# A change to a kernel

A Trainium2 kernel in raw Bass. Each change is traced through the code before it is run; then its result is given, and at the end why.

## The inputs

From the reference program:

~~~python
D_MODEL = 1024
BATCH = 1
SEQ = 256
DEPTH = 2
CHUNK = 128
N_SGU_GROUPS = 8
SGU_WIDTH = D_MODEL
SGU_GROUP = SGU_WIDTH // N_SGU_GROUPS
DIFF_HEAD_DIM = 64
N_DIFF_HEADS = D_MODEL // (2 * DIFF_HEAD_DIM)
DIFF_QK_WIDTH = N_DIFF_HEADS * 2 * DIFF_HEAD_DIM
DIFF_V_WIDTH = N_DIFF_HEADS * 2 * DIFF_HEAD_DIM
Q_BLOCK = 128
ROPE_THETA = 10000.0
N_BRANCH = 2
IN_WIDTH = 2 * SGU_WIDTH + 2 * DIFF_QK_WIDTH + DIFF_V_WIDTH + N_BRANCH * D_MODEL
SPLITS = [SGU_WIDTH, 2 * SGU_WIDTH, 2 * SGU_WIDTH + DIFF_QK_WIDTH,
          2 * SGU_WIDTH + 2 * DIFF_QK_WIDTH,
          2 * SGU_WIDTH + 2 * DIFF_QK_WIDTH + DIFF_V_WIDTH]
D_FF = 2816
ALPHA = (2.0 * DEPTH) ** 0.25
BETA = (8.0 * DEPTH) ** -0.25
LN_EPS = 1e-5
CHUNK_2 = 64
HEAD_DIM = 64
NORM_EPS = 1e-6
D_RWKV = D_MODEL // 2
N_RWKV_HEADS = D_RWKV // HEAD_DIM
D_CONV = D_MODEL // 2
CONV_WIDTH = 31
LORA_DECAY = 64
LORA_ICLR = 64
LORA_GATE = 128
GN_EPS = 1e-5 * HEAD_DIM
CONV_LN_EPS = 1e-5
N_C_LAYERS = DEPTH // 2
def setup_inputs(seed=0):
    out = dict(first_inputs(seed))
    for name, value in second_inputs(seed + 1).items():
        if name != "x":
            out[name + "_2"] = value
    return out
def setup_inputs(seed=0):
    import zlib
    import numpy as np
    out = dict(_drawn_inputs(seed))
    spreads = {}
    factors = {'gate_b': 8.0,
     'sgu_ln_g': 8.0,
     'sgu_ln_b': 8.0,
     'sgu_b': 8.0,
     'diff_ln_g': 8.0,
     'a_lnx_g_2': 4.812,
     'a_lnx_b_2': 3.525,
     'b_ln_g_2': 3.396,
     'b_ln_b_2': 3.613,
     'c_q_norm_g_2': 7.673,
     'c_k_norm_g_2': 8.0}
    for name, (base, spread) in spreads.items():
        noise = np.random.default_rng([zlib.crc32(name.encode()), seed]).standard_normal(out[name].shape)
        drawn = base * np.exp(spread * noise) if base else spread * noise
        out[name] = __import__('jax').numpy.asarray(drawn.astype(out[name].dtype))
    for name, factor in factors.items():
        out[name] = (out[name] * factor).astype(out[name].dtype)
    return out
~~~

## The kernel

This version passes the check below. Parts that the changes do not touch are left out, as marked.

~~~python
import math
from contextlib import ExitStack, contextmanager
import numpy as np
import concourse.bass as bass
import concourse.mybir as mybir
P = 128
T = 256
TB = T // P
D = 1024
KT = D // P
FF = 2816
STEP = 256
STEPS = FF // STEP
DEPTH = 2
HALF = 512
SLOTS = 6
UNIT = 2048
# ... lines 18 to 22 left out
HD = 64
# ... lines 24 to 37 left out
class Counts:
    def __init__(self, engine, held):
        self.engine, self.held, self.loops = engine, held, []
        self.seen = {n: 1 for n in STARTED}
    def so_far(self, name):
        v = self.seen.get(name, 0)
        for i, per_pass in self.loops:
            if per_pass.get(name, 0):
                v = i * per_pass[name] + v
        return v
    def count(self, name, k=1):
        self.seen[name] = self.seen.get(name, 0) + k
    def next(self, name, k=1):
        self.count(name, k)
        return self.so_far(name)
    def hold(self):
        self.engine.sem_inc(self.held, 1)
    @contextmanager
    def loop(self, n, which):
        per_pass = PER_PASS.get(which, {})
        before = dict(self.seen)
# ... lines 59 to 80 left out
def program(nc, a, out):
# ... lines 82 to 93 left out
    wf = [sb(f"wf{s}", [P, UNIT])[:, :] for s in range(4)]
    wh = [sb(f"wh{s}", [P, UNIT], f32r)[:, :] for s in range(4)]
    wl = [sb(f"wl{s}", [P, UNIT], f32r)[:, :] for s in range(4)]
# ... lines 97 to 103 left out
    hTh = [sb("hTh", [P, 2, T], f32r)]
    hTl = [sb("hTl", [P, 2, T], f32r)]
    assert nc.sbuf_base == hT_at + 2 * 4 * 2 * T
    hid = sb("hid", [P, TB, STEP])
    sil = sb("sil", [P, TB, STEP])
    gains = sb("gains", [P, 2, D])
    ident = sb("ident", [P, P])
    mhalf = sb("mhalf", [P, P + 1])
    scale = mhalf[:, P:P + 1]
# ... lines 113 to 116 left out
    ssq = sb("ssq", [P, 4])
    bank = [ctx.enter_context(nc.psum_tensor(f"bank{i}", [P, HALF], f32)) for i in range(8)]
# ... lines 119 to 131 left out
    for s, (f_at, h_at, l_at) in enumerate(((4096, 6144, 8192), (0, 10240, 12288)), 4):
        wf.append(part(f_at, UNIT))
        wh.append(over(f"wh{s}", h_at, UNIT)[:, :])
        wl.append(over(f"wl{s}", l_at, UNIT)[:, :])
    hTh.append(over("hTh1", 2048, 2, T))
    hTl.append(over("hTl1", 2560, 2, T))
# ... lines 138 to 146 left out
    rope1 = hid[:, :, :].rearrange("p b n -> p (b n)")
    rope2 = sil[:, :, :].rearrange("p b n -> p (b n)")
    qh, kh = ([t[:, w, :] for t in (hid, sil)] for w in range(2))
# ... lines 150 to 159 left out
    cs = part(14344, 2, TB, HD)
    tri = part(14600, P)
    lam_t = part(14728, 4, HD)
    lam_c = part(14984, 4)
    laminit = part(14988, DEPTH, 2)
    dgain = part(14992, P)
    negm_f, identb_f = part(15120, P), part(15248, 64)
    negm_wide, identb = negm_f.bitcast(bf16), identb_f.bitcast(bf16)
    negm = negm_wide[:, P:T]
# ... lines 169 to 175 stand in the diff
    new("tr", "xt_hi", "xt_ready", "x_ready", "gen0", "gen1")
    new("var", "rstd", "gains_ld", "dve", "act", "pool")
    new("sgu_ld", "v_ready", "sgw_tr", "sgw_ready", "sgu_mm", "ha_ready")
    new("rope", "rope_tr", "qk_ready")
    new("s_ready0", "s_ready1", "smax", "e_ready", "a_ready", "a_tr", "aT_ready", "o_ready", "o_out")
    new("o_sq", "hb_ready", "gate_on", "m_ready", "lam_e", "lam_s", "qh_ready", "out_st")
    new("sq", "x_new", "done", "head_var", "head_rstd", "c_ld", "sel_ready", "fsq", "fabs", "fln", "cumT_ready", "eT1_tr", "eT1_ready")
    new("mu_ld", "ab_ld", "late_ld", "q_ready", "prev0_ld", "prev1_ld", "lmix", "lora_ready", "lora_tr", "loraT_ready", "ups_mm", "za_ready")
    new("sag_ready", "g_ready", "cum_mm", "exp_ready", "tot_mm", "tot_ready", "kk_ready", "kk_sq", "k_new", "ab_ready", "rk_ready")
    new("cw_tr", "cw_ready", "glu_ready", "glu_tr", "gluT_ready", "conv_done", "convT", "conv_n", "yb_ready", "v_in")
    new("rows_tr", "rows_ready", "gram_mm", "gram_ready", "n_ready", "turned", "z_mm", "zp_ready", "d_mm", "d_ready", "dt_mm", "dt_ready")
    new("w_mm", "w_ready", "u_mm", "u_ready", "s_mm", "state_in", "y_mm", "yc_ready", "yc_sq", "ya_ready")
    new("made", "tap", "tap0", "tap_in", "rk_made", "bonus_done", "post_made")
    SEM = {n: ctx.enter_context(nc.semaphore(n)) for n in names}
# ... lines 190 to 227 left out
    lora_up = hid[:, :, :].rearrange("p b n -> p (b n)")
# ... lines 229 to 241 left out
    N_t, D_t, DT_t, Z_t = ([wf[s][:, g * HALF:(g + 1) * HALF].rearrange("p (a t) -> p a t", a=4) for g in range(4)]
# ... lines 243 to 262 left out
    cumh, cuml = hTh[0][0:FOX, 0, :], hTl[0][0:FOX, 0, :]
# ... lines 264 to 266 left out
    fabs = hid.rearrange("p b n -> p (b n)")[0:FOX, 0:T]
# ... lines 268 to 270 left out
    selr = wh[5][0:FOX, :].rearrange("p (a t) -> p a t", a=FOX)
    fsq = (rope1, rope2)
    @block.sync
    def _(sp):
        c = Counts(sp, SEM["held"])
        def load(s, *pieces):
            sp.wait_ge(SEM[f"lo{s}"], c.so_far(f"lo{s}"))
            c.count(f"lo{s}")
            for dst, src in pieces:
                sp.dma_start(dst, src).then_inc(SEM[f"ld{s}"], 16)
        def rows(w):
            return w.rearrange("(k p) n -> p k n", p=P)
        def up_unit(w1, w3, j, s, h):
            dst = wf[s].rearrange("p (k n) -> p k n", k=4)
            load(s, *((dst[:, :, m * STEP:(m + 1) * STEP],
                       rows(w)[:, 4 * h:4 * h + 4, ds(j * STEP, STEP)]) for m, w in enumerate((w1, w3))))
        def up(w1, w3, j, s):
            for h in range(2):
                up_unit(w1, w3, j, s + h, h)
        def down(w2, j, s=2):
            load(s, (wf[s].rearrange("p (k n) -> p k n", k=2), rows(w2[ds(j * STEP, STEP), :])))
        def half_panel(w, col, s, h):
            load(s, (wf[s].rearrange("p (k n) -> p k n", k=4), rows(w)[:, 4 * h:4 * h + 4, ds(col, HALF)]))
# ... lines 294 to 316 stand in the diff
            panel(w_in, 13 * HALF, 1)
            panel(w_br[0], HALF, 1)
            for p in range(2):
                panel(w_br[1], p * HALF, p)
            sp.wait_ge(SEM["hb_ready"], c.next("hb_ready", TB))
            up_unit(w1[1], w3[1], 0, 4, 0)
            for p in range(2):
                panel(w_out, p * HALF, p)
            up_unit(w1[1], w3[1], 0, 5, 1)
            ffn(w1[1], w3[1], w2[1], True)
        w1, w3, w2 = a["ffn_w_gate_2"], a["ffn_w_up_2"], a["ffn_w_down_2"]
        ffn(w1[0, 0], w3[0, 0], w2[0, 0])
# ... lines 329 to 332 left out
        load(0, (wf[0].rearrange("p (k n) -> p k n", k=KT), rows(wa)[:, :, 2560:2816]))
# ... lines 334 to 342 left out
        sp.wait_ge(SEM["y_mm"], c.next("y_mm", TB))
        ffn(w1[0, 1], w3[0, 1], w2[0, 1])
        ffn(w1[1, 0], w3[1, 0], w2[1, 0])
# ... lines 346 to 349 left out
        load(4, (wf[4][:, 0:KT * FOX].rearrange("p (k n) -> p k n", k=KT), rows(wc)[:, :, 4 * D:4 * D + FOX]))
# ... lines 351 to 354 left out
        sp.wait_ge(SEM["hb_ready"], c.next("hb_ready", 2 * TB))
        ffn(w1[1, 1], w3[1, 1], w2[1, 1])
        for b in range(TB):
            sp.wait_ge(SEM["done"], c.next("done"))
            sp.dma_start(out[0].rearrange("(b p) n -> p b n", p=P)[:, b, :], x[:, b, :]).then_inc(SEM["out_st"], 16)
        sp.wait_ge(SEM["out_st"], c.next("out_st", 16 * TB))
    @block.gpsimd
    def _(pool):
        c = Counts(pool, SEM["held"])
# ... lines 364 to 366 left out
        def power(dst, src, n, got, to):
            pool.wait_ge(SEM[got], c.next(got))
            pool.tensor_tensor(dst, src, mhalf[:, 0:n], ALU.pow).then_inc(SEM[to], 1)
        def norm(b):
            power(rstd[:, b:b + 1], ve[:, b:b + 1], 1, "var", "rstd")
        def pre_norm(b):
            power(rstd[:, b:b + 1], ve[:, b:b + 1], 1, "pre_var", "pre_rstd")
        def new_x():
            pool.wait_ge(SEM["x_ready"], c.next("x_ready", TB))
        def layer_norm(l, i):
# ... lines 377 to 383 stand in the diff
            gb = a["gate_b"][l]
            gains_load(gb[0:1, :], gb[1:2, :])
            pool.wait_ge(SEM["used5"], c.next("used5", 2))
            for dst, src in ((sgu_gb[:, 0, :], bcast_row(a["sgu_ln_g"][l:l + 1, :], D)),
                             (sgu_gb[:, 1, :], bcast_row(a["sgu_ln_b"][l:l + 1, :], D)),
                             (sgu_w, a["sgu_w"][l].rearrange("g t r -> t g r")),
                             (sgu_bT, a["sgu_b"][l].rearrange("g t -> t g")),
                             (part(14728, 256), bcast_row(a["lam"][l:l + 1].rearrange("a k n -> a (k n)"), 256)),
                             (dgain, bcast_row(a["diff_ln_g"][l:l + 1, :], P))):
                pool.dma_start(dst, src).then_inc(SEM["sgu_ld"], 16)
            for b in range(TB):
                norm(b)
# ... lines 396 to 399 left out
            c.count("used5")
# ... lines 401 to 403 left out
            for b in range(TB):
                norm(b)
# ... lines 406 to 410 left out
        def two_norms(l, post, pre_l, pre):
            gains_load(g2[l, post:post + 1, :], g2[pre_l, pre:pre + 1, :])
            for b in range(TB):
                norm(b)
# ... lines 415 to 421 left out
        for dst, src in ((mu_lora, bcast_row(mu[0:1, 1536:1792], LORA)), (mu_k, bcast_row(mu[0:1, RW:2 * RW], RW)),
                         (decay_base, bcast_row(a["a_decay_base_2"], RW))):
            pool.dma_start(dst, src).then_inc(SEM["mu_ld"], 16)
        two_norms(0, 1, 0, 2)
        pool.dma_start(gflat[:, 0:1538], a["c_masks"]).then_inc(SEM["ab_ld"], 16)
        pool.wait_ge(SEM["used5"], c.next("used5", 2))
# ... lines 428 to 430 left out
        for dst, src in ((lora_up[0:64, :], a["a_decay_up_2"][0]),
                         (lora_up[64:128, :], a["a_iclr_up_2"][0])):
            pool.dma_start(dst, src).then_inc(SEM["ab_ld"], 16)
        pool.wait_ge(SEM["pool"], c.next("pool"))
        def shift(dst, src, got):
            pool.wait_ge(SEM["q_ready"], c.next("q_ready"))
            pool.dma_start(dst[1:P, :, :], src[0:P - 1, :, :]).then_inc(SEM[got], 16)
            pool.dma_start(dst[0:1, 1, :], src[P - 1:P, 0, :]).then_inc(SEM[got], 16)
        shift(lora_p, lora_q, "prev0_ld")
        for dst, src in ((gate_up, a["a_gate_up_2"][0]), (k_a, bcast_row(a["a_k_a_2"], RW)),
                         (iclr_base, bcast_row(a["a_iclr_base_2"], RW))):
            pool.dma_start(dst, src).then_inc(SEM["ab_ld"], 16)
        shift(kp, kq, "prev1_ld")
        for dst, src in ((convw_rows[0:31, :], a["b_conv_w_2"][0]), (convw_rows[31:32, :], a["b_conv_b_2"]),
                         (mu_r, bcast_row(mu[0:1, 0:RW], RW))):
            pool.dma_start(dst, src).then_inc(SEM["ab_ld"], 16)
# ... lines 447 to 451 left out
        for dst, src in ((r_k, bcast_row(a["a_r_k_2"].rearrange("o h n -> o (h n)"), RW)),
                         (conv_g, bcast_row(a["b_ln_g_2"], RW)), (conv_b, bcast_row(a["b_ln_b_2"], RW)),
                         (lnx_g, bcast_row(a["a_lnx_g_2"], RW)), (lnx_b, bcast_row(a["a_lnx_b_2"], RW))):
            pool.dma_start(dst, src).then_inc(SEM["late_ld"], 16)
        shift(kp, kq, "prev0_ld")
        shift(kp, kq, "prev1_ld")
        def product(dst, s0, s1, op=ALU.mult):
            pool.tensor_tensor(dst, s0, s1, op).then_inc(SEM["made"], 1)
# ... lines 460 to 481 left out
        for b in range(TB):
            norm(b)
# ... lines 484 to 492 left out
        for dst, src in loads:
            pool.dma_start(dst, src).then_inc(SEM["c_ld"], 16)
# ... lines 495 to 498 left out
        pool.wait_ge(SEM["used5"], c.next("used5", 3))
# ... lines 500 to 508 left out
        for b in range(TB):
            norm(b)
    @block.scalar
    def _(act):
        c = Counts(act, SEM["held"])
        def prep(s, dmas=1):
            act.wait_ge(SEM[f"ld{s}"], c.next(f"ld{s}", 16 * dmas))
            act.wait_ge(SEM[f"used{s}"], c.so_far(f"used{s}"))
            c.count(f"used{s}")
            act.activation(wh[s], wf[s], ACT.Copy).then_inc(SEM[f"hi{s}"], 1)
        def take_x(b, banks=(6, 7)):
            for r in range(2):
                act.wait_ge(SEM["tr"], c.next("tr"))
                act.activation(xTh[:, 4 * r:4 * r + 4, b * P:(b + 1) * P],
                               bank[banks[r]][:, :].rearrange("p (k t) -> p k t", k=4), ACT.Copy).then_inc(SEM["xt_hi"], 1)
        def silu(b, bk):
            act.activation(sil[:, b, :], bank[bk][:, 0:STEP], ACT.Silu).then_inc(SEM["h_silu"], 1)
        def first_up(b, bk):
            act.wait_ge(SEM["up"], c.next("up"))
            silu(b, bk)
        def take_hidden(b, i):
            act.wait_ge(SEM["ht_tr"], c.next("ht_tr"))
            act.activation(hTh[i][:, :, b * P:(b + 1) * P],
                           bank[6][:, :].rearrange("p (k t) -> p k t", k=2)[:, :, b * P:(b + 1) * P], ACT.Copy)\
               .then_inc(SEM["ht_hi"], 1)
        def square_sum(b):
            if b == 0:
                act.wait_ge(SEM["half"], c.next("half"))
            else:
                act.wait_ge(SEM["used3"], c.so_far("used3"))
            for h in range(2):
                act.activation(y[:, b, h * HALF:(h + 1) * HALF], bank[2 * b + h][:, :], ACT.Square,
                               accum_out=ssq[:, 2 * b + h:2 * b + h + 1]).then_inc(SEM["sq"], 1)
        def new_square_sum(b):
# ... lines 543 to 549 stand in the diff
            prep(2)
            if before[1]:
                new_square_sum(1)
            first_up(0, 4)
            take_hidden(0, 1)
            first_up(0, 5)
            take_x(1)
            take_hidden(0, 0)
            act.wait_ge(SEM["used5"], c.so_far("used5"))
            silu(1, 4)
            take_hidden(1, 1)
            prep(0, 2)
            act.wait_ge(SEM["used1"], c.so_far("used1"))
            silu(1, 5)
# ... lines 564 to 569 stand in the diff
                act.wait_ge(SEM["used1"], c.so_far("used1"))
                for b in range(TB):
                    silu(b, 4 + b)
                prep(1, 2)
                act.wait_ge(SEM["ht_tr"], c.next("ht_tr"))
                act.activation(hTh[0][:, :, :], bank[6][:, :].rearrange("p (k t) -> p k t", k=2), ACT.Copy)\
                   .then_inc(SEM["ht_hi"], 1)
                prep(2)
            if after:
                lead, norm = after
                prep(4, lead)
            first_up(0, 4)
            take_hidden(0, 1)
            if after:
                prep(5, lead)
            if not after or norm[0]:
                square_sum(0)
            else:
                c.count("half")
            if after:
                prep(0, lead)
                if norm[1]:
                    new_square_sum(0)
            act.wait_ge(SEM["used1"], c.so_far("used1"))
            silu(1, 5)
            take_hidden(1, 1)
            if after:
                take_x(0, (4, 7))
        def into_mixer(norm):
            if norm[0]:
                square_sum(1)
            prep(1)
            if norm[1]:
                new_square_sum(1)
            prep(2)
            take_x(1)
            prep(3)
        def out_of_mixer(norm):
            if norm[0]:
                square_sum(0)
            else:
                c.count("half")
            prep(0, 2)
            if norm[1]:
                new_square_sum(0)
            take_x(0)
        def evac(s, at, fn):
            act.wait_ge(SEM[f"used{s}"], c.so_far(f"used{s}"))
            for b in range(TB):
                ins = fn(b, bank[2 * b + at][:, :])
            ins.then_inc(SEM[f"gen{at}"], 1)
            c.count(f"gen{at}")
# ... lines 622 to 637 stand in the diff
            evac(5, 1, to_uv(0, 0))
            evac(1, 0, to_uv(0, 1))
            preps(0)
            evac(3, 1, to_uv(1, 0))
            preps(1)
            evac(1, 0, to_uv(1, 1))
            preps(0)
            act.wait_ge(SEM["lam_s"], c.next("lam_s"))
            act.activation(lam_c[:, 0:2], lam_c[:, 0:2], ACT.Exp).then_inc(SEM["lam_e"], 1)
            def take_panel(n):
                for b in range(TB):
                    act.wait_ge(SEM["rope_tr"], c.next("rope_tr"))
                    act.activation(qkT[:, n // 2, 4 * (n % 2):4 * (n % 2) + 4, b * P:(b + 1) * P],
                                   bank[6 + b][:, :].rearrange("p (h t) -> p h t", h=4), ACT.Copy,
# ... lines 652 to 657 left out
            evac(3, 1, lambda b, t: act.activation(val[:, b, 0:HALF], t, ACT.Copy))
            take_panel(3)
            preps(1)
            evac(1, 0, lambda b, t: act.activation(val[:, b, HALF:D], t, ACT.Copy))
# ... lines 662 to 670 left out
            def take_turned():
                act.wait_ge(SEM["a_tr"], c.next("a_tr"))
                act.activation(aT, bank[6][:, 0:384].rearrange("p (k t) -> p k t", k=3), ACT.Copy).then_inc(SEM["aT_ready"], 1)
            def take_output(h):
# ... lines 675 to 680 left out
                act.activation(y[:, :, h * P:(h + 1) * P], bank[7][:, 0:T].rearrange("p (b e) -> p b e", b=TB), ACT.Copy)\
                   .then_inc(SEM["o_out"], 1)
                c.count("o_out")
            for h, s in enumerate((2, 3, 0, 1, 2, 3, 2, 3)):
# ... lines 685 to 688 left out
                if h == 6:
                    take_x(0, (1, 3))
                if h:
                    take_output(h - 1)
            take_x(1, (4, 5))
# ... lines 694 to 701 left out
            take_x(0)
            preps(1)
            take_x(1)
# ... lines 705 to 717 left out
        act.wait_ge(SEM["used5"], c.so_far("used5"))
# ... lines 719 to 731 left out
        act.activation(loraT, bank[4][:, :].rearrange("p (w t) -> p w t", w=2), ACT.Copy).then_inc(SEM["loraT_ready"], 1)
# ... lines 733 to 738 left out
        act.activation(convw, bank[5][:, 0:P].rearrange("p (c j) -> p c j", c=4), ACT.Copy).then_inc(SEM["cw_ready"], 1)
        prep(2)
        def lora_out(b):
# ... lines 742 to 745 left out
            act.activation(g_t[:, b, :], bank[4][:, :], ACT.Copy).then_inc(SEM["g_ready"], 1)
# ... lines 747 to 762 left out
        for b in range(TB):
            act.wait_ge(SEM["glu_tr"], c.next("glu_tr"))
            act.activation(gluT[:, :, CONV - 1 + b * P:CONV - 1 + (b + 1) * P],
                           bank[6 + b][:, :].rearrange("p (c t) -> p c t", c=4), ACT.Copy).then_inc(SEM["gluT_ready"], 1)
# ... lines 767 to 770 left out
        def take_rows(g, w):
            act.wait_ge(SEM["rows_tr"], c.next("rows_tr"))
            q = 2 * (g % 2)
            act.activation(rows_T[g // 2][:, q:q + 2, w:4:2, :],
                           bank[4 + g][:, :].rearrange("p (q w t) -> p q w t", q=2, w=2), ACT.Copy).then_inc(SEM["rows_ready"], 1)
        def copied(dst, g, at, got, to):
            act.wait_ge(SEM[got], c.next(got))
            act.activation(dst[g], bank[at + g % 2][:, :].rearrange("p (a t) -> p a t", a=4), ACT.Copy).then_inc(SEM[to], 1)
        def taken(dst, b, bk, got, to):
            act.wait_ge(SEM[got], c.next(got))
            act.activation(dst[:, b, :], bank[bk][:, :], ACT.Copy).then_inc(SEM[to], 1)
# ... lines 782 to 805 left out
        def silu_conv(b):
            act.wait_ge(SEM["conv_n"], c.next("conv_n"))
            act.activation(y_conv[:, b, :], y_conv[:, b, :], ACT.Silu).then_inc(SEM["yb_ready"], 1)
# ... lines 809 to 825 left out
        def norm_in(s, at, half, squares=fsq):
# ... lines 827 to 831 left out
            for b in range(TB):
                act.activation(squares[b], y[:, b, half * HALF:(half + 1) * HALF], ACT.Square).then_inc(SEM["fsq"], 1)
        def take_heads(w, half, banks=(6, 7)):
# ... lines 835 to 861 left out
        act.wait_ge(SEM["ld4"], c.next("ld4", 16))
        act.wait_ge(SEM["used4"], c.so_far("used4"))
        c.count("used4")
        act.activation(wh[4][:, 0:KT * FOX], wf[4][:, 0:KT * FOX], ACT.Copy).then_inc(SEM["hi4"], 1)
# ... lines 866 to 919 left out
    def _(dve):
        c = Counts(dve, SEM["held"])
        def low(s):
            dve.wait_ge(SEM[f"hi{s}"], c.next(f"hi{s}"))
            c.count(f"used{s}")
            c.count(f"lo{s}")
            dve.tensor_tensor(wl[s], wf[s], wh[s].bitcast(f32), ALU.subtract).then_inc(SEM[f"lo{s}"], 1)
# ... lines 927 to 932 left out
        def take_x(b, banks=(6, 7)):
            for r in range(2):
                dve.wait_ge(SEM["xt_hi"], c.next("xt_hi"))
                at = slice(4 * r, 4 * r + 4), slice(b * P, (b + 1) * P)
                dve.tensor_tensor(xTl[:, at[0], at[1]], bank[banks[r]][:, :].rearrange("p (k t) -> p k t", k=4),
                                  xTh[:, at[0], at[1]].bitcast(f32), ALU.subtract).then_inc(SEM["xt_ready"], 1)
        def gated(b, bk, half):
            dve.wait_ge(SEM["h_silu"], c.next("h_silu"))
            return dve.scalar_tensor_tensor(hid[:, b, :], sil[:, b, :], half, bank[bk][:, STEP:2 * STEP], ALU.mult, ALU.mult)
        def take_hidden(b, i):
            dve.wait_ge(SEM["ht_hi"], c.next("ht_hi"))
            at = slice(b * P, (b + 1) * P)
            dve.tensor_tensor(hTl[i][:, :, at], bank[6][:, :].rearrange("p (k t) -> p k t", k=2)[:, :, at],
                              hTh[i][:, :, at].bitcast(f32), ALU.subtract).then_inc(SEM["ht_ready"], 1)
        def summed(b):
            if b == 0:
                dve.wait_ge(SEM["half"], c.next("half"))
# ... lines 950 to 958 left out
        def normalise(dst, src, gb, b, to):
            settle(dve.scalar_tensor_tensor(src[:, b, :], src[:, b, :], mv[:, b, 0:1], gb[:, 0, :], ALU.subtract, ALU.mult))
            dve.wait_ge(SEM["rstd"], c.next("rstd"))
            dve.scalar_tensor_tensor(dst[:, b, :], src[:, b, :], rstd[:, b:b + 1], gb[:, 1, :], ALU.mult, ALU.add)\
# ... lines 963 to 966 left out
        def pre_var(b):
            dve.wait_ge(SEM["sq"], c.next("sq"))
            dve.tensor_scalar(ve[:, b:b + 1], ssq[:, 2 * b:2 * b + 1], 1.0 / D, RMS_EPS, ALU.mult, ALU.add)\
               .then_inc(SEM["pre_var"], 1)
        def pre(b, gain):
            dve.wait_ge(SEM["pre_rstd"], c.next("pre_rstd"))
            dve.scalar_tensor_tensor(y[:, b, :], x[:, b, :], rstd[:, b:b + 1], gain, ALU.mult, ALU.mult)\
               .then_inc(SEM["x_ready"], 1)
        class LayerNorm:
# ... lines 976 to 987 left out
            def pre_variance(self, b):
                if self.then_rms:
                    pre_var(b)
# ... lines 991 to 993 left out
        class RmsNorm:
            def __init__(self, factor, last=False):
                self.factor, self.last, self.to_rms = factor, last, not last
            def variance(self, b):
                if b == 0:
                    c.count("half")
                dve.wait_ge(SEM["sq"], c.next("sq", 2))
                settle(dve.tensor_tensor(ssq[:, 2 * b:2 * b + 1], ssq[:, 2 * b:2 * b + 1], ssq[:, 2 * b + 1:2 * b + 2], ALU.add))
                dve.tensor_scalar(ve[:, b:b + 1], ssq[:, 2 * b:2 * b + 1], 1.0 / (D * self.factor ** 2),
# ... lines 1003 to 1007 left out
                    at = slice(h * HALF, (h + 1) * HALF)
                    ins = dve.scalar_tensor_tensor(y[:, b, at], bank[2 * b + h][:, :], rstd[:, b:b + 1], gains[:, 0, at],
                                                   ALU.mult, ALU.mult)
                settle(ins)
                dve.tensor_tensor(x[:, b, :], x[:, b, :], y[:, b, :], ALU.add).then_inc(SEM["done" if self.last else "x_new"], 1)
            def pre_variance(self, b):
                if not self.last:
                    pre_var(b)
# ... lines 1016 to 1022 stand in the diff
            if before and before.to_rms:
                low(1)
                before.pre_variance(1)
                gated(0, 4, half).then_inc(SEM["h_ready"], 1)
                before.pre_scaled(1)
            else:
                gated(0, 4, half).then_inc(SEM["h_ready"], 1)
                low(1)
            take_hidden(0, 1)
            low(2)
            gated(0, 5, half).then_inc(SEM["h_ready"], 1)
            take_x(1)
            take_hidden(0, 0)
            gated(1, 4, half).then_inc(SEM["h_ready"], 1)
            take_hidden(1, 1)
            low(0)
            gated(1, 5, half).then_inc(SEM["h_ready"], 1)
# ... lines 1040 to 1045 stand in the diff
                for b in range(TB):
                    ins = gated(b, 4 + b, half)
                ins.then_inc(SEM["h_ready"], 1)
                low(1)
                dve.wait_ge(SEM["ht_hi"], c.next("ht_hi"))
                dve.tensor_tensor(hTl[0][:, :, :], bank[6][:, :].rearrange("p (k t) -> p k t", k=2),
                                  hTh[0][:, :, :].bitcast(f32), ALU.subtract).then_inc(SEM["ht_ready"], 1)
                low(2)
            gated(0, 4, half).then_inc(SEM["h_ready"], 1)
            take_hidden(0, 1)
            if not after.last:
                low(4)
                low(5)
            after.variance(0)
            after.scaled(0)
            after.pre_variance(0)
            gated(1, 5, half).then_inc(SEM["h_ready"], 1)
            after.pre_scaled(0)
            take_hidden(1, 1)
            if not after.last:
                low(0)
                take_x(0, (4, 7))
        def into_mixer(norm):
            norm.variance(1)
            norm.scaled(1)
            low(1)
            norm.pre_variance(1)
            norm.pre_scaled(1)
            low(2)
            take_x(1)
            low(3)
        def out_of_mixer(norm):
            norm.variance(0)
            norm.scaled(0)
            norm.pre_variance(0)
# ... lines 1081 to 1095 stand in the diff
            lows(0)
            c.count("gen1")
            lows(1)
            c.count("gen0")
            lows(0)
            dve.wait_ge(SEM["gen0"], c.so_far("gen0"))
            dve.wait_ge(SEM["gen1"], c.so_far("gen1"))
            dve.wait_ge(SEM["sgu_ld"], c.next("sgu_ld", 16 * 6))
            for b in range(TB):
# ... lines 1105 to 1110 left out
            for n in range(4):
                p, at = n % 2, 1 - n % 2
                dve.wait_ge(SEM[f"used{2 * at + 1}"], c.so_far(f"used{2 * at + 1}"))
                for b in range(TB):
                    src = bank[2 * b + at][:, :].rearrange("p (h m d) -> p h m d", m=2, d=HD // 2)
                    r2 = rope2.rearrange("p (h m d) -> p h m d", m=2, d=HD // 2)
                    cos = cs[:, 0:1, b, :].broadcast_to([P, 8, HD])
                    sin = cs[:, 1:2, b, :].rearrange("p a (m d) -> p a m d", m=2)
# ... lines 1119 to 1132 left out
            settle(dve.tensor_tensor(lam_c[:, 2:3], lam_c[:, 1:2], lam_c[:, 0:1], ALU.subtract))
            settle(dve.tensor_tensor(lam_c[:, 2:3], lam_c[:, 2:3], laminit[:, l, 0:1], ALU.subtract))
            for r in range(2):
                dve.wait_ge(SEM["sgw_tr"], c.next("sgw_tr"))
                dve.tensor_tensor(sgu_wT[:, 4 * r:4 * r + 4, :], bank[4 + r][:, :].rearrange("p (g t) -> p g t", g=4),
                                  tri[:, :].rearrange("p (a t) -> p a t", a=1).broadcast_to([P, 4, P]), ALU.mult)\
# ... lines 1139 to 1239 left out
            norm = LayerNorm(l == DEPTH - 1)
# ... lines 1241 to 1246 left out
        dve.wait_ge(SEM["used5"], c.so_far("used5"))
# ... lines 1248 to 1322 left out
        def masked(dst, bk, mask, got, to):
            dve.wait_ge(SEM[got], c.next(got))
            dve.tensor_tensor(dst, bank[bk][:, :].rearrange("p (a t) -> p a t", a=4), four(mask), ALU.mult).then_inc(SEM[to], 1)
# ... lines 1326 to 1345 left out
        def with_identity(g, behind):
            dve.wait_ge(SEM["gram_ready"], c.so_far("gram_ready") + behind)
            dve.tensor_tensor(N_t[g], N_t[g], four(ident[:, :]), ALU.add).then_inc(SEM["n_ready"], 1)
# ... lines 1349 to 1452 left out
        def half_x(b, r, bk):
            dve.wait_ge(SEM["xt_hi"], c.next("xt_hi"))
            at = slice(4 * r, 4 * r + 4), slice(b * P, (b + 1) * P)
            dve.tensor_tensor(xTl[:, at[0], at[1]], bank[bk][:, :].rearrange("p (k t) -> p k t", k=4),
                              xTh[:, at[0], at[1]].bitcast(f32), ALU.subtract).then_inc(SEM["xt_ready"], 1)
# ... lines 1458 to 1485 left out
        dve.wait_ge(SEM["hi4"], c.next("hi4"))
        c.count("used4")
        at = slice(0, KT * FOX)
        dve.tensor_tensor(wl[4][:, at], wf[4][:, at], wh[4][:, at].bitcast(f32), ALU.subtract).then_inc(SEM["lo4"], 1)
# ... lines 1490 to 1496 left out
        dve.wait_ge(SEM["used4"], c.so_far("used4"))
# ... lines 1498 to 1565 left out
        ffn(full, last, 1.0)
# ... lines 1567 to 1569 left out
    def _(pe):
        c = Counts(pe, SEM["held"])
# ... lines 1572 to 1575 left out
        def tile(s, k, q, b, o):
            r = slice(q * HALF, (q + 1) * HALF)
            t = slice(b * P, (b + 1) * P)
            return three(o, xTh[:, k, t], xTl[:, k, t], wh[s][:, r], wl[s][:, r], k == 0, k == KT - 1)
        def unit(s, h, b, o, tiles=(0, 1, 2, 3)):
            if b == 0 and 0 in tiles:
                pe.wait_ge(SEM[f"lo{s}"], c.next(f"lo{s}"))
            for q in tiles:
                ins = tile(s, 4 * h + q, q, b, o)
            if b == TB - 1 and 3 in tiles:
                ins.then_inc(SEM[f"used{s}"], 1)
            return ins
# ... lines 1588 to 1603 left out
        def x_in():
            pe.wait_ge(SEM["xt_ready"], c.next("xt_ready"))
        def turn(b, src, ready, banks=(6, 7)):
            if ready:
                pe.wait_ge(SEM[ready], c.next(ready))
            for r in range(2):
                for q in range(4):
                    k = 4 * r + q
                    ins = pe.transpose(bank[banks[r]][:, q * P:(q + 1) * P],
                                       src(b, k) if callable(src) else src[:, b, k * P:(k + 1) * P], ident[:, :])
                ins.then_inc(SEM["tr"], 1)
        def hidden(b):
            pe.wait_ge(SEM["h_ready"], c.next("h_ready"))
            for k in range(2):
                ins = pe.transpose(bank[6][:, k * T + b * P:k * T + (b + 1) * P], hid[:, b, k * P:(k + 1) * P], ident[:, :])
            ins.then_inc(SEM["ht_tr"], 1)
        def down(s, i, b, ks, first=False, last=False):
            t = slice(b * P, (b + 1) * P)
            for k in ks:
                for n in range(2):
                    r = slice(k * D + n * HALF, k * D + (n + 1) * HALF)
# ... lines 1625 to 1631 stand in the diff
            ins.then_inc(SEM["up"], 1)
            unit(0, 0, 0, bank[5][:, :])
            hidden(0)
            unit(1, 1, 0, bank[5][:, :]).then_inc(SEM["up"], 1)
            pe.wait_ge(SEM["ht_ready"], c.next("ht_ready"))
            turn(1, src, ready)
            pe.wait_ge(SEM["lo2"], c.next("lo2"))
            down(2, 1, 0, (0, 1), first=True)
            x_in()
            unit(4, 0, 1, bank[4][:, :])
            hidden(0)
            x_in()
            unit(5, 1, 1, bank[4][:, :])
            unit(0, 0, 1, bank[5][:, :])
            hidden(1)
            unit(1, 1, 1, bank[5][:, :])
# ... lines 1648 to 1653 stand in the diff
                pe.wait_ge(SEM["ht_ready"], c.next("ht_ready"))
                pe.wait_ge(SEM["lo2"], c.next("lo2"))
                for b in range(TB):
                    ins = down(2, 0, b, (0, 1))
                ins.then_inc(SEM["used2"], 1)
                pe.wait_ge(SEM["h_ready"], c.next("h_ready"))
                for k in range(2):
                    for b in range(TB):
                        ins = pe.transpose(bank[6][:, k * T + b * P:k * T + (b + 1) * P], hid[:, b, k * P:(k + 1) * P], ident[:, :])
                ins.then_inc(SEM["ht_tr"], 1)
            for h in range(2):
                ins = unit(h, h, 0, bank[4][:, :])
            ins.then_inc(SEM["up"], 1)
            pe.wait_ge(SEM["ht_ready"], c.next("ht_ready"))
            pe.wait_ge(SEM["lo2"], c.next("lo2"))
            down(2, 0, 0, (0,))
            hidden(0)
            down(2, 0, 0, (1,))
            pe.wait_ge(SEM["ht_ready"], c.next("ht_ready"))
            pe.wait_ge(SEM["lo3"], c.next("lo3"))
            down(3, 1, 0, (0, 1), last=True).then_inc(SEM["half"], 1)
            for h in range(2):
                unit(h, h, 1, bank[5][:, :])
            down(2, 0, 1, (0,))
            hidden(1)
            down(2, 0, 1, (1,)).then_inc(SEM["used2"], 1)
            if nxt is not None:
                turn(0, nxt, "x_ready", (4, 7))
            pe.wait_ge(SEM["ht_ready"], c.next("ht_ready"))
            down(3, 1, 1, (0, 1), last=True).then_inc(SEM["used3"], 1)
        def into_mixer(src):
            for h in range(2):
                x_in()
                unit(4 + h, h, 0, bank[1][:, :])
            unit(0, 0, 0, bank[0][:, :])
            unit(1, 1, 0, bank[0][:, :], (0, 1))
            turn(1, src, "x_ready")
            unit(1, 1, 0, bank[0][:, :], (2, 3))
            for h in range(2):
                x_in()
                unit(4 + h, h, 1, bank[3][:, :])
            for h in range(2):
                unit(h, h, 1, bank[2][:, :])
            c.count("gen1")
            c.count("gen0")
        def last_blocks(src):
            for h in range(2):
                unit(h, h, 1, bank[2][:, :])
            unit(2, 0, 1, bank[3][:, :])
            turn(0, src, "x_ready")
            unit(3, 1, 1, bank[3][:, :])
        def turn_panel(n):
            for b in range(TB):
                pe.wait_ge(SEM["rope"], c.next("rope"))
                if 0 < n < 3:
                    pe.wait_ge(SEM["qk_ready"], c.next("qk_ready"))
                for q in range(4):
# ... lines 1711 to 1720 stand in the diff
            for n in range(4):
                panel(1 - n % 2, 1 - n % 2)
                if n:
                    turn_panel(n - 1)
            pe.wait_ge(SEM["sgu_ld"], c.next("sgu_ld", 16 * 6))
            for r in range(2):
                for q in range(4):
                    ins = pe.transpose(bank[4 + r][:, q * P:(q + 1) * P], sgu_w[:, 4 * r + q, :], ident[:, :])
# ... lines 1729 to 1757 left out
            def turn_weights():
                pe.wait_ge(SEM["a_ready"], c.next("a_ready"))
                for j in range(3):
                    ins = pe.transpose(bank[6][:, j * P:(j + 1) * P], a_t[:, j * P:(j + 1) * P], ident[:, :])
# ... lines 1762 to 1770 left out
            def half_panel(p, b):
                for h in range(2):
                    ins = unit(2 * p + h, h, b, bank[2 * b + p][:, :])
# ... lines 1774 to 1786 left out
            unit(3, 1, 0, bank[0][:, :])
            turn(0, u_t, None, (1, 3))
# ... lines 1789 to 1813 left out
            unit(1, 1, 0, bank[0][:, :]).then_inc(SEM["pb"], 1)
# ... lines 1815 to 1830 left out
            ins.then_inc(SEM["half"], 1)
# ... lines 1832 to 2012 left out
        def second_exit(src, ready):
# ... lines 2014 to 2023 left out
            ins.then_inc(SEM["half"], 1)
# ... lines 2025 to 2031 left out
        def turn_heads(half, banks=(6, 7)):
# ... lines 2033 to 2078 left out
        pe.wait_ge(SEM["lo4"], c.next("lo4"))
# ... lines 2080 to 2082 left out
        ins.then_inc(SEM["used4"], 1)
# ... lines 2084 to 2147 left out
        unit(3, 1, 0, bank[0][:, :]).then_inc(SEM["half"], 1)
# ... lines 2149 to 2156 left out
def constants():
# ... lines 2158 to 2167 left out
    before, up_to = r[:, None] < r[None, :], r[:, None] <= r[None, :]
    first = r[:, None] < HD
# ... lines 2170 to 2200 left out
~~~

## The check

Each version is built for the chip and then run in the instruction-level simulator with its race detector on. The run must end, and the outputs must be finite and agree with the reference within bounds. A version can fail by a data race, a semaphore race, a deadlock, NaN or inf, wrong values, a read of memory that it has not written, or a refusal by the build. The simulator fills memory that was never written with NaN and refuses most reads of bytes that still belong to an earlier tile.

## Change 1, to the kernel above

~~~diff
--- before.py
+++ after.py
@@ -169,7 +169,7 @@
     names = []
     def new(*ns):
         names.extend(ns)
-    new("held", "const_ld", "half", "pre_var", "pre_rstd")
+    new("held", "start_ld", "const_ld", "warm", "first_hi", "first_lo", "half", "pre_var", "pre_rstd")
     for s in range(SLOTS):
         new(f"ld{s}", f"hi{s}", f"lo{s}", f"used{s}")
     new("up", "pb", "h_silu", "h_ready", "ht_tr", "ht_hi", "ht_ready")
@@ -294,23 +294,29 @@
         def panel(w, col, pair):
             for h in range(2):
                 half_panel(w, col, 2 * pair + h, h)
-        def ffn(w1, w3, w2, led=False):
+        def ffn(w1, w3, w2, led=False, first=False):
             if not led:
                 up(w1, w3, 0, 4)
             up(w1, w3, 1, 0)
             down(w2, 0)
+            if first:
+                constants_in()
             down(w2, STEPS - 1, 3)
             with c.loop(STEPS - 2, "sp ffn") as j:
                 up(w1, w3, j + 2, 0)
                 down(w2, j + 1)
+        def constants_in():
+            for dst, src in ((mhalf[:, :], a["c_mhalf"]), (cs, a["c_rope"]), (tri, a["c_tri"]), (laminit, a["c_laminit"]),
+                             (negm_f, a["c_negm"]), (identb_f, a["c_identb"])):
+                sp.dma_start(dst, src).then_inc(SEM["const_ld"], 16)
+        sp.dma_start(ident[:, :], a["c_ident"]).then_inc(SEM["start_ld"], 16)
+        sp.dma_start(x[:, :, :], a["x"][0].rearrange("(b p) n -> p b n", p=P)).then_inc(SEM["start_ld"], 16)
         for n in STARTED:
             sp.sem_inc(SEM[n], 1)
-        sp.dma_start(ident[:, :], a["c_ident"]).then_inc(SEM["const_ld"], 16)
-        sp.dma_start(x[:, :, :], a["x"][0].rearrange("(b p) n -> p b n", p=P)).then_inc(SEM["const_ld"], 16)
         for l in range(DEPTH):
             w1, w3, w2 = (a[n][l] for n in ("ffn_w1", "ffn_w3", "ffn_w2"))
             w_in, w_br, w_out = (a[n][l] for n in ("w_in", "w_branch", "w_out"))
-            ffn(w1[0], w3[0], w2[0])
+            ffn(w1[0], w3[0], w2[0], first=l == 0)
             for n, pair in enumerate((2, 0, 1, 0, 1, 0, 1, 0, 1, 0, 1, 0, 1)):
                 panel(w_in, n * HALF, pair)
             panel(w_br[0], 0, 0)
@@ -377,7 +383,8 @@
             gains_load(a["ln_g"][l, i:i + 1, :], a["ln_b"][l, i:i + 1, :])
             for b in range(TB):
                 norm(b)
-        pool.wait_ge(SEM["const_ld"], c.next("const_ld", 16 * 8))
+        pool.memset(ssq[:, 0:1], 0.0).then_inc(SEM["warm"], 1)
+        pool.wait_ge(SEM["const_ld"], c.next("const_ld", 16 * 6))
         for l in range(DEPTH):
             layer_norm(l, 0)
             new_x()
@@ -543,7 +550,7 @@
             act.wait_ge(SEM["x_new"], c.next("x_new"))
             act.activation(y[:, b, :], x[:, b, :], ACT.Square, accum_out=ssq[:, 2 * b:2 * b + 1]).then_inc(SEM["sq"], 1)
         LN, RMS, LN_RMS = (False, False), (True, True), (False, True)
-        def ffn(before, after):
+        def skewed_head(before):
             if before[0]:
                 square_sum(1)
             prep(1, 2)
@@ -564,6 +571,39 @@
             take_hidden(1, 0)
             prep(1, 2)
             prep(2)
+        def take_both(i):
+            act.wait_ge(SEM["ht_tr"], c.next("ht_tr"))
+            act.activation(hTh[i][:, :, :], bank[6][:, :].rearrange("p (k t) -> p k t", k=2), ACT.Copy)               .then_inc(SEM["ht_hi"], 1)
+        def first_head():
+            act.wait_ge(SEM["warm"], c.next("warm"))
+            act.activation(ssq[:, 1:2], ssq[:, 0:1], ACT.Silu)
+            take_x(0)
+            act.wait_ge(SEM["ld4"], c.next("ld4", 32))
+            c.count("used4")
+            half = UNIT // 2
+            act.activation(wh[4][:, 0:half], wf[4][:, 0:half], ACT.Copy).then_inc(SEM["first_hi"], 1)
+            act.activation(wh[4][:, half:UNIT], wf[4][:, half:UNIT], ACT.Copy).then_inc(SEM["hi4"], 1)
+            take_x(1, (2, 3))
+            prep(5, 2)
+            prep(0, 2)
+            first_up(0, 4)
+            prep(1, 2)
+            act.wait_ge(SEM["used5"], c.so_far("used5"))
+            silu(1, 5)
+            prep(2)
+            take_both(1)
+            first_up(0, 4)
+            prep(0, 2)
+            act.wait_ge(SEM["used1"], c.so_far("used1"))
+            silu(1, 5)
+            prep(1, 2)
+            take_both(0)
+            prep(2)
+        def ffn(before, after):
+            if before:
+                skewed_head(before)
+            else:
+                first_head()
             prep(3)
             with c.loop(STEPS - 3, "act ffn"):
                 prep(0, 2)
@@ -622,16 +662,10 @@
         def preps(pair):
             prep(2 * pair)
             prep(2 * pair + 1)
-        for dst, src in ((mhalf[:, :], a["c_mhalf"]), (cs, a["c_rope"]), (tri, a["c_tri"]), (laminit, a["c_laminit"]),
-                         (negm_f, a["c_negm"]), (identb_f, a["c_identb"])):
-            act.dma_start(dst, src).then_inc(SEM["const_ld"], 16)
-        act.wait_ge(SEM["const_ld"], c.next("const_ld", 16 * 8))
-        prep(4, 2)
-        take_x(0)
-        prep(5, 2)
-        prep(0, 2)
         for l in range(DEPTH):
-            ffn(LN, (1, LN))
+            ffn(LN if l else None, (1, LN))
+            if l == 0:
+                act.wait_ge(SEM["const_ld"], c.next("const_ld", 16 * 6))
             into_mixer(LN)
             def to_uv(i, p):
                 return lambda b, t: act.activation(uv[:, i, b, p * HALF:(p + 1) * HALF], t, ACT.Gelu)
@@ -1016,7 +1050,36 @@
             def pre_scaled(self, b):
                 if not self.last:
                     pre(b, gains[:, 1, :])
-        def ffn(before, after, half):
+        def take_both(i):
+            dve.wait_ge(SEM["ht_hi"], c.next("ht_hi"))
+            dve.tensor_tensor(hTl[i][:, :, :], bank[6][:, :].rearrange("p (k t) -> p k t", k=2),
+                              hTh[i][:, :, :].bitcast(f32), ALU.subtract).then_inc(SEM["ht_ready"], 1)
+        def first_head(half):
+            cols = UNIT // 2
+            take_x(0)
+            dve.wait_ge(SEM["first_hi"], c.next("first_hi"))
+            dve.tensor_tensor(wl[4][:, 0:cols], wf[4][:, 0:cols], wh[4][:, 0:cols].bitcast(f32), ALU.subtract)\
+               .then_inc(SEM["first_lo"], 1)
+            dve.wait_ge(SEM["hi4"], c.next("hi4"))
+            c.count("used4")
+            c.count("lo4")
+            dve.tensor_tensor(wl[4][:, cols:UNIT], wf[4][:, cols:UNIT], wh[4][:, cols:UNIT].bitcast(f32), ALU.subtract)\
+               .then_inc(SEM["lo4"], 1)
+            take_x(1, (2, 3))
+            low(5)
+            low(0)
+            gated(0, 4, half).then_inc(SEM["h_ready"], 1)
+            low(1)
+            gated(1, 5, half).then_inc(SEM["h_ready"], 1)
+            take_both(1)
+            low(2)
+            gated(0, 4, half).then_inc(SEM["h_ready"], 1)
+            low(0)
+            gated(1, 5, half).then_inc(SEM["h_ready"], 1)
+            low(1)
+            take_both(0)
+            low(2)
+        def skewed_head(before, half):
             if before:
                 before.variance(1)
                 before.scaled(1)
@@ -1040,6 +1103,11 @@
             take_hidden(1, 0)
             low(1)
             low(2)
+        def ffn(before, after, half, first=False):
+            if first:
+                first_head(half)
+            else:
+                skewed_head(before, half)
             low(3)
             with c.loop(STEPS - 3, "dve ffn"):
                 low(0)
@@ -1081,15 +1149,12 @@
             norm.pre_scaled(0)
             low(0)
             take_x(0)
-        dve.wait_ge(SEM["const_ld"], c.next("const_ld", 16 * 8))
-        low(4)
-        take_x(0)
-        low(5)
-        low(0)
         norm = None
         for l in range(DEPTH):
             ln = LayerNorm()
-            ffn(norm, ln, 0.5)
+            ffn(norm, ln, 0.5, l == 0)
+            if l == 0:
+                dve.wait_ge(SEM["const_ld"], c.next("const_ld", 16 * 6))
             into_mixer(ln)
             c.count("gen1")
             c.count("gen0")
@@ -1625,7 +1690,41 @@
                     ins = three(bank[2 * b + n][:, :], hTh[i][:, k, t], hTl[i][:, k, t], wh[s][:, r], wl[s][:, r],
                                 first and k == 0, last and k == 1)
             return ins
-        def ffn(src, ready, nxt):
+        def both_hidden():
+            for k in range(2):
+                for b in range(TB):
+                    ins = pe.transpose(bank[6][:, k * T + b * P:k * T + (b + 1) * P], hid[:, b, k * P:(k + 1) * P], ident[:, :])
+            ins.then_inc(SEM["ht_tr"], 1)
+        def first_head():
+            turn(0, x, None)
+            turn(1, x, None, (2, 3))
+            x_in()
+            pe.wait_ge(SEM["first_lo"], c.next("first_lo"))
+            for q in (0, 1):
+                tile(4, q, q, 0, bank[4][:, :])
+            pe.wait_ge(SEM["lo4"], c.next("lo4"))
+            for q in (2, 3):
+                tile(4, q, q, 0, bank[4][:, :])
+            x_in()
+            x_in()
+            unit(4, 0, 1, bank[5][:, :])
+            unit(5, 1, 0, bank[4][:, :]).then_inc(SEM["up"], 1)
+            x_in()
+            unit(5, 1, 1, bank[5][:, :])
+            pe.wait_ge(SEM["h_ready"], c.next("h_ready"))
+            unit(0, 0, 0, bank[4][:, :])
+            pe.wait_ge(SEM["h_ready"], c.next("h_ready"))
+            both_hidden()
+            unit(1, 1, 0, bank[4][:, :]).then_inc(SEM["up"], 1)
+            for h in range(2):
+                unit(h, h, 1, bank[5][:, :])
+            pe.wait_ge(SEM["ht_ready"], c.next("ht_ready"))
+            pe.wait_ge(SEM["lo2"], c.next("lo2"))
+            down(2, 1, 0, (0, 1), first=True)
+            down(2, 1, 1, (0, 1), first=True).then_inc(SEM["used2"], 1)
+            pe.wait_ge(SEM["h_ready"], c.next("h_ready", 2))
+            both_hidden()
+        def skewed_head(src, ready):
             for h in range(2):
                 x_in()
                 ins = unit(4 + h, h, 0, bank[4][:, :])
@@ -1648,6 +1747,11 @@
             pe.wait_ge(SEM["ht_ready"], c.next("ht_ready", 2))
             down(2, 1, 1, (0, 1), first=True).then_inc(SEM["used2"], 1)
             hidden(1)
+        def ffn(src, ready, nxt):
+            if ready:
+                skewed_head(src, ready)
+            else:
+                first_head()
             with c.loop(STEPS - 3, "pe ffn"):
                 for h in range(2):
                     whole_unit(h, h, [bank[4][:, :], bank[5][:, :]])
@@ -1711,10 +1815,11 @@
                     ins = pe.transpose(bank[6 + b][:, q * P:(q + 1) * P],
                                        y[:, b, (n % 2) * HALF + q * P:(n % 2) * HALF + (q + 1) * P], ident[:, :])
                 ins.then_inc(SEM["rope_tr"], 1)
-        pe.wait_ge(SEM["const_ld"], c.next("const_ld", 16 * 8))
-        turn(0, x, None)
+        pe.wait_ge(SEM["start_ld"], c.next("start_ld", 16 * 2))
         for l in range(DEPTH):
             ffn(x, "x_ready" if l else None, x)
+            if l == 0:
+                pe.wait_ge(SEM["const_ld"], c.next("const_ld", 16 * 6))
             into_mixer(x)
             panel(1, 1)
             panel(0, 0)
~~~

### Trace

1. Hunks in order.
- Semaphores: adds `start_ld`, `warm`, `first_hi`, `first_lo`.
- SP: `ident` and `x` load on `start_ld`. Six constants (`mhalf`, `cs`, `tri`, `laminit`, `negm_f`, `identb_f`) move from the ACT queue to `constants_in()` on `const_ld`, after `down(w2, 0)` of the first ffn.
- Pool: new memset of `ssq[:, 0:1]` on `warm`; the `const_ld` wait goes from 128 to 96.
- ACT: new `first_head`, `take_both`; a warm-up Silu from `ssq[:, 0:1]` to `ssq[:, 1:2]`; slot 4 copied in halves; the prologue is removed; the `const_ld` wait moves after the first ffn.
- DVE: new `first_head`, `take_both`; `wl[4]` in halves; same move of the wait.
- PE: new `first_head`, `both_hidden`; banks 2 to 7; waits on `start_ld` 32, with `const_ld` later.

2. Load counts. `start_ld` gets two DMAs of 16 and PE waits for 32. `const_ld` gets six of 16 and each engine waits for 96. Both waits are the full totals, so no partial count meets them.

3. Can `constants_in` stall? SP issues slots 4, 5, 0, 1, 2, each a first use that waits on `lo{s}` at its start value, then the constants. Nothing before them needs `const_ld`. Pool waits for 96, then `gains_load` and `norm` on `mhalf`; the first `rstd` is needed only at the end of the ffn. No cycle forms.

4. Do the constants overlap staging? `wf[4]` is `part(4096, 2048)`, `wh4` at 6144, `wl4` at 8192, `wf5` at 0, `wh5` at 10240, `wl5` at 12288 to 14336, `hTh1`/`hTl1` at 2048 to 3072. `cs` starts at 14344, past all of them. The later load of `cs` and the arena constants after it lands on bytes that the ffn does not use.

5. Removed waits. ACT and DVE no longer wait for the `x`/`ident` loads. ACT's first reads of transposed data follow `tr`, which PE raises after `start_ld`. DVE's read of `x` in `after.variance(0)` follows `xt_hi`, hence `tr`, hence `start_ld` 32. The chain is transitive and holds.

6. The `tr`/`xt` chain. PE `turn(0)` writes banks 6, 7 (`tr` 1, 2), and `turn(1, ..., (2, 3))` writes banks 2, 3 (`tr` 3, 4). ACT reads them in order and raises `xt_hi` 1 to 4. DVE raises `xt_ready` 1 to 4. PE makes four `x_in()` calls:
- Tiles k=0..3, b=0, follow `xt_ready` 1.
- `unit(4, 0, 1)` follows 3, which is b=1, k=0..3.
- `unit(5, 1, 0)` needs 2, already passed.
- `unit(5, 1, 1)` follows 4.
Banks 2, 3 are rewritten by `down(2, 1, 1)` after `xt_ready` 4, and bank 6 by `both_hidden` after the same count.

7. Slot 4 halves. ACT waits `ld4` 32 (two DMAs in `up_unit`). Tiles q=0, 1 read columns 0:1024, guarded by `first_lo`. Tiles q=2, 3 read 1024:2048, guarded by `lo4`. ACT and DVE each count `used4` once, DVE counts `lo4` once, and PE takes one `next("lo4")` and raises `used4` in `unit(4, 0, 1)`. These match the old `prep(4)`/`low(4)`. The skipped `used4` wait was a first-use wait.

8. First hidden step, banks 4 and 5.
- `up` 1 lets ACT run `silu(0, 4)` (`h_silu` 1); DVE `gated(0, 4)` gives `h_ready` 1.
- PE waits `h_ready` 1 before `unit(0, 0, 0, bank[4])`, so both readers of bank 4 are done.
- ACT waits `used5` after `prep(5)` counted it, so `silu(1, 5)` follows `unit(5, 1, 1)`; `gated(1, 5)` gives `h_ready` 2.
- PE waits 2 before `both_hidden` reads `hid` and before bank 5 is rewritten.

9. Second step. Does `first_up(0, 4)` overwrite `sil[:, 0]` early? It follows `up` 2, behind `h_ready` 2 on PE, so the DVE reads are complete. Does `gated(0, 4)` overwrite `hid[:, 0]` under the transposes? DVE first ran `take_both(1)`, which waits `ht_hi` 1, hence `ht_tr` 1. The final `both_hidden` waits `h_ready` 4 and follows `ht_ready` 1, so bank 6 has been read by both engines, DVE after ACT through `ht_hi`.

10. Deadlock walk.
- ACT `prep(2)` is a first use; `take_both(1)` needs `h_ready` 2, which DVE gives after `low(1)`, and `hi1` came earlier.
- ACT's second `prep(0, 2)` waits `used0`, raised by PE `unit(0, 0, 1)`, which has no ACT dependency left. Its load needs SP past `down(..., 3)` and `lo0`, both met.
- `silu(1, 5)` waits `used1` from `unit(1, 1, 1)`.
- DVE `low(0)` follows `hi0`, then `gated(1, 5)` gives `h_ready` 4. PE reaches the final transposes after `lo2` and `ht_ready` 1, both earlier on DVE.
- The second `prep(2)` waits `used2` from the `down` pair.
The second `low(s)` overwrites `wl[s]` only after `hi{s}`, which follows `used{s}`. Every wait has a producer that can run.

11. State at loop entry. The head has done `prep` 0, 1, 2 twice each, as the skewed head with its prologue did. `ht_ready` has two increments and PE took one; the loop's `next("ht_ready")` takes 2 before `down(2, 0, ...)` on `hTh[0]`. Step 0 sits in `hTh[1]` against `w2` step 0, and step 1 in `hTh[0]` against step 1. The `first=True` matmuls start banks 0 to 3 at k=0. The values are unchanged.

12. The warm-up Silu. Its read of `ssq[:, 0:1]` follows `warm`, so the bytes are written. Its write `ssq[:, 1:2]` carries no `then_inc`. Who touches these columns next? With LN, `square_sum` is skipped. The first later use is `new_square_sum(0)` in the last layer (`accum_out=ssq[:, 0:1]`), then `square_sum(0)` writing column 1. Both run on ACT itself, after waits on `x_new` or `half`. Those counts descend from later ACT increments such as `xt_hi` and `hi4`.

13. Is that enough? The Trainium skill (PSUM — Partial Sum Buffer) gives the ScalarE queue as strict FIFO, with an attached increment firing on completion, while it warns that issue alone signals nothing. Here the next engine instruction on ACT, the `take_x` copy, carries the `xt_hi` increment, and the chain DVE, PE, back to ACT passes through it. `silu` and `prep` sit on the same FIFO. Lines 950 to 958 and 976 to 987 are left out, so any LayerNorm use of `ssq` in them is not visible; such a use would follow `half`, behind the same chain.

14. Legality. The Pool memset targets SBUF fp32. The Silu has SBUF operands with one column. The DVE subtractions on bank 6 take one PSUM input; those on slot 4 take two SBUF inputs that both start at partition 0. No tile is added.

15. Weighing. Counts agree across the engines, banks 2 to 7 are guarded, and no wait is left without a producer. The riskiest new access is the unsignalled write to `ssq[:, 1:2]`, closed through the following `then_inc(SEM["xt_hi"], 1)` on the same queue. Next is the rewrite of bank 4, closed by `pe.wait_ge(SEM["h_ready"], c.next("h_ready"))`. The forecast is a pass, with a race report as the residual risk.

Verdict before the run: it passes the check (chance of passing: 77 in 100).

### Result

The version passed the check. It also gave the right result on a Trainium2 chip.

## Why change 1 passed

A near version failed with a data race:

~~~text
PsumBankConflict: PSUM bank conflict (core 0): Activation READ(bank6) and the earlier PE WRITE(bank6) both use PSUM bank 6, partitions 0-31, and nothing orders them: the earlier instruction is PE instruction #144 and engine Activation is only synchronized with PE instructions through #130.
Prior Instruction I-5677 :  PE Matmult out=[dt.float32@bank6_set+384:[[512, 128], [1, 128]]] in=[dt.float32@ident_set:[[128, 128], [1, 128]], dt.float32@hid_set+384:[[512, 128], [1, 128]]] start_tensor_calc=True stop_tensor_calc=True is_transpose=True tile_size=(128, 128) tile_position=(0, 0)  update:S[ht_tr]++1
[cut]
~~~

From that version to this one:

~~~diff
--- before.py
+++ after.py
@@ -572,4 +572,7 @@
             prep(1, 2)
             prep(2)
+        def take_both(i):
+            act.wait_ge(SEM["ht_tr"], c.next("ht_tr"))
+            act.activation(hTh[i][:, :, :], bank[6][:, :].rearrange("p (k t) -> p k t", k=2), ACT.Copy)               .then_inc(SEM["ht_hi"], 1)
         def first_head():
             act.wait_ge(SEM["warm"], c.next("warm"))
@@ -585,17 +588,15 @@
             prep(0, 2)
             first_up(0, 4)
-            take_hidden(0, 1)
             prep(1, 2)
             act.wait_ge(SEM["used5"], c.so_far("used5"))
             silu(1, 5)
-            take_hidden(1, 1)
             prep(2)
+            take_both(1)
             first_up(0, 4)
             prep(0, 2)
             act.wait_ge(SEM["used1"], c.so_far("used1"))
             silu(1, 5)
-            take_hidden(0, 0)
-            take_hidden(1, 0)
             prep(1, 2)
+            take_both(0)
             prep(2)
         def ffn(before, after):
@@ -1050,4 +1051,8 @@
                 if not self.last:
                     pre(b, gains[:, 1, :])
+        def take_both(i):
+            dve.wait_ge(SEM["ht_hi"], c.next("ht_hi"))
+            dve.tensor_tensor(hTl[i][:, :, :], bank[6][:, :].rearrange("p (k t) -> p k t", k=2),
+                              hTh[i][:, :, :].bitcast(f32), ALU.subtract).then_inc(SEM["ht_ready"], 1)
         def first_head(half):
             cols = UNIT // 2
@@ -1065,15 +1070,13 @@
             low(0)
             gated(0, 4, half).then_inc(SEM["h_ready"], 1)
-            take_hidden(0, 1)
             low(1)
             gated(1, 5, half).then_inc(SEM["h_ready"], 1)
-            take_hidden(1, 1)
+            take_both(1)
             low(2)
             gated(0, 4, half).then_inc(SEM["h_ready"], 1)
             low(0)
             gated(1, 5, half).then_inc(SEM["h_ready"], 1)
-            take_hidden(0, 0)
-            take_hidden(1, 0)
             low(1)
+            take_both(0)
             low(2)
         def skewed_head(before, half):
@@ -1688,4 +1691,9 @@
                                 first and k == 0, last and k == 1)
             return ins
+        def both_hidden():
+            for k in range(2):
+                for b in range(TB):
+                    ins = pe.transpose(bank[6][:, k * T + b * P:k * T + (b + 1) * P], hid[:, b, k * P:(k + 1) * P], ident[:, :])
+            ins.then_inc(SEM["ht_tr"], 1)
         def first_head():
             turn(0, x, None)
@@ -1704,17 +1712,17 @@
             x_in()
             unit(5, 1, 1, bank[5][:, :])
-            hidden(0)
+            pe.wait_ge(SEM["h_ready"], c.next("h_ready"))
             unit(0, 0, 0, bank[4][:, :])
-            hidden(1)
+            pe.wait_ge(SEM["h_ready"], c.next("h_ready"))
+            both_hidden()
             unit(1, 1, 0, bank[4][:, :]).then_inc(SEM["up"], 1)
             for h in range(2):
                 unit(h, h, 1, bank[5][:, :])
-            pe.wait_ge(SEM["ht_ready"], c.next("ht_ready", 2))
+            pe.wait_ge(SEM["ht_ready"], c.next("ht_ready"))
             pe.wait_ge(SEM["lo2"], c.next("lo2"))
             down(2, 1, 0, (0, 1), first=True)
-            hidden(0)
             down(2, 1, 1, (0, 1), first=True).then_inc(SEM["used2"], 1)
-            hidden(1)
-            c.count("ht_ready")
+            pe.wait_ge(SEM["h_ready"], c.next("h_ready", 2))
+            both_hidden()
         def skewed_head(src, ready):
             for h in range(2):
~~~

The fragile place is PSUM bank 6, which PE writes and ACT and DVE read. The rule comes from the Trainium skill (PSUM — Partial Sum Buffer): two engines in one bank and quadrant collide even on disjoint columns. The message applies the same rule.

In the near version, PE's second pair was `hidden(0)`, `down(2, 1, 1, ...)`, `hidden(1)`. Instruction #144 writes `bank6_set+384` from `hid_set+384`, which is b=1, k=1, the last transpose of `hidden(1)`. If `three` issues three matmuls (its body is left out), PE's count reaches 130 at the second `hidden(0)` and 144 after 12 matmuls and 2 transposes.

On that count the reader is ACT's `take_hidden(0, 0)`, which waits only for `ht_tr` 3, raised by instruction #130. `hidden(1)` waited for `h_ready` 4, which DVE raised in `gated(1, 5, half)` before its own `take_hidden(0, 0)`, so nothing ordered the pair.

The same `hidden` calls stand in `skewed_head`. There, each `hidden(1)` follows either an `ht_ready` wait or an `h_ready` that DVE raises after its `take_hidden` of block 0.

In this version `both_hidden` raises `ht_tr` once, on the fourth transpose, and `take_both` reads after it. DVE reads after `ht_hi`. `pe.wait_ge(SEM["ht_ready"], c.next("ht_ready"))` holds the second `both_hidden` until both reads are done.

The trace in hindsight. Step 9 decided it: the last `both_hidden` follows `h_ready` 4 and `ht_ready` 1, and DVE reads bank 6 behind `ht_hi`.

Step 1 is false in "banks 2 to 7": `down(2, 1, 0, ...)` writes `bank[2 * b + n]` with b=0, so `first_head` uses banks 0 to 7. Step 11 has banks 0 to 3 right.

Step 15 ranked `ssq[:, 1:2]` riskiest and left bank 6, where the near version broke, out of its ranking of risks.

Steps 5, 12 and 14 rested on left-out lines (LayerNorm, `part`). Step 13 took completion order from a FIFO statement. The race detector accepted the `ssq` write; the one correct chip run does not prove that order.

To carry over. When hand-synchronised PE transposes fill one PSUM bank block by block, check that each later write waits on a count raised after the reads of the earlier block, or that the reads wait for the last block's write, as `take_both` does; disjoint columns give no protection. Follow that count to its place in the raising engine's order.
